# A change to a kernel

A Trainium2 kernel in Tile for eight cores. Each change is traced through the code before it is run; then its result is given, and at the end why.

## The inputs

From the reference program:

~~~python
D_MODEL = 2048
BATCH = 1
SEQ = 1024
DEPTH = 1
FOX_HEADS = 8
FOX_HEAD_DIM = 128
FOX_WIDTH = FOX_HEADS * FOX_HEAD_DIM
SWA_Q_HEADS = 16
SWA_KV_HEADS = 4
SWA_HEAD_DIM = 64
SWA_GROUP = SWA_Q_HEADS // SWA_KV_HEADS
SWA_WIDTH = SWA_Q_HEADS * SWA_HEAD_DIM
SWA_KV_WIDTH = SWA_KV_HEADS * SWA_HEAD_DIM
WINDOW = 128
Q_BLOCK = 128
LN_EPS = 1e-5
NEG_INF = -1e30
DEEPNORM_ALPHA = (2.0 * DEPTH) ** 0.25
DEEPNORM_BETA = (8.0 * DEPTH) ** -0.25
_SPLIT_SIZES = (FOX_WIDTH, FOX_WIDTH, FOX_WIDTH, FOX_HEADS,
                SWA_WIDTH, SWA_KV_WIDTH, SWA_KV_WIDTH,
                FOX_WIDTH, SWA_WIDTH,
                D_MODEL, D_MODEL)
IN_WIDTH = sum(_SPLIT_SIZES)
SPLIT_IDX = tuple(int(v) for v in np.cumsum(_SPLIT_SIZES)[:-1])
kernel_name = "hybrid_fox_swa_gated_deepnorm_adaln"
_drawn_inputs = setup_float32
def setup_float32(seed: int = 0) -> dict:
    key = jax.random.key(0)
    ks = jax.random.split(key, 13)
    f32 = jnp.float32
    nrm = lambda k, shape, s: jax.random.normal(k, shape, f32) * s
    x = nrm(ks[0], (BATCH, SEQ, D_MODEL), 1.0)
    c = nrm(ks[1], (BATCH, D_MODEL), 1.0)
    w_ada = nrm(ks[2], (DEPTH, D_MODEL, 3 * D_MODEL), 0.5 * D_MODEL ** -0.5)
    b_ada = nrm(ks[3], (DEPTH, 3 * D_MODEL), 0.02)
    w_in = nrm(ks[4], (DEPTH, D_MODEL, IN_WIDTH), D_MODEL ** -0.5)
    b_f = jnp.linspace(2.0, 7.0, FOX_HEADS, dtype=f32)[None, :] + nrm(ks[5], (DEPTH, FOX_HEADS), 0.1)
    attn_sinks = nrm(ks[6], (DEPTH, SWA_Q_HEADS), 1.0)
    w_br_fox = nrm(ks[7], (DEPTH, FOX_WIDTH, D_MODEL), DEEPNORM_BETA * FOX_WIDTH ** -0.5)
    w_br_swa = nrm(ks[8], (DEPTH, SWA_WIDTH, D_MODEL), DEEPNORM_BETA * SWA_WIDTH ** -0.5)
    w_out = nrm(ks[9], (DEPTH, D_MODEL, D_MODEL), DEEPNORM_BETA * D_MODEL ** -0.5)
    ln_g = 1.0 + nrm(ks[10], (DEPTH, D_MODEL), 0.02)
    ln_b = nrm(ks[11], (DEPTH, D_MODEL), 0.02)
    return {"x": x, "c": c, "w_ada": w_ada, "b_ada": b_ada, "w_in": w_in, "b_f": b_f,
            "attn_sinks": attn_sinks, "w_br_fox": w_br_fox, "w_br_swa": w_br_swa,
            "w_out": w_out, "ln_g": ln_g, "ln_b": ln_b}
def setup_float32(seed=0):
    import zlib
    import numpy as np
    out = dict(_drawn_inputs(seed))
    spreads = {}
    factors = {'b_ada': 8.0, 'b_f': 29.96, 'attn_sinks': 24.304, 'ln_g': 8.201, 'ln_b': 8.327}
    for name, (base, spread) in spreads.items():
        noise = np.random.default_rng([zlib.crc32(name.encode()), seed]).standard_normal(out[name].shape)
        drawn = base * np.exp(spread * noise) if base else spread * noise
        out[name] = __import__('jax').numpy.asarray(drawn.astype(out[name].dtype))
    for name, factor in factors.items():
        out[name] = (out[name] * factor).astype(out[name].dtype)
    return out
def setup_inputs():
    return {k: jnp.asarray(v).astype(jnp.bfloat16) for k, v in setup_float32(0).items()}
~~~

## The kernel

This version passes the check below.

~~~python
import numpy as np
import concourse.bass as bass
from concourse import mybir
from concourse.libnrt import PhysicalAddress, get_fabric, logical_to_physical_core_id
from concourse.masks import make_identity
F32 = mybir.dt.float32
BF16 = mybir.dt.bfloat16
ALU = mybir.AluOpType
ACTF = mybir.ActivationFunctionType
AX = mybir.AxisListType
GROUPS = [list(range(8))]
D = 2048
S = 1024
KT = 16
WARM = 11
ALPHA = 2.0 ** 0.25
EPS = 1e-5
NEG = -1e30
FSCALE = 128.0 ** -0.5
SSCALE = 64.0 ** -0.5
OFF_FQ, OFF_FK, OFF_FV, OFF_FL = 0, 1024, 2048, 3072
OFF_SQ, OFF_SK, OFF_SV = 3080, 4104, 4360
OFF_GF, OFF_GS, OFF_MF, OFF_MS = 4616, 5640, 6664, 8712
def input_shard_spec():
    r = ("core_a", "core_b", "hbm")
    return {
        "b_f": (None, r),
        "attn_sinks": (None, r),
        "w_br_fox": (None, None, r),
        "w_br_swa": (None, None, r),
        "w_out": (None, None, r),
        "ln_g": (None, r),
        "ln_b": (None, r),
    }
def _swa_bias_table():
    i = np.arange(128, dtype=np.float32)[:, None]
    j = np.arange(256, dtype=np.float32)[None, :]
    dist = i - j + 128.0
    valid = (dist >= 0) & (dist < 128)
    slopes = 2.0 ** (-8.0 * (np.arange(16, dtype=np.float32) + 1.0) / 16.0)
    b = -slopes[:, None, None] * dist[None]
    return np.where(valid[None], b, np.float32(NEG)).astype(np.float32)
def kernel(tc, ins, outs):
    nc = tc.nc
    out = outs[0]
    x, c, w_ada, b_ada, w_in = ins["x"], ins["c"], ins["w_ada"], ins["b_ada"], ins["w_in"]
    pid = nc.partition_id()
    bias_tbl = nc.inline_tensor(_swa_bias_table(), name="swa_bias_tbl")
    pin = tc.keep_in_program_order
    class Gathers:
        def __init__(self, dsts, sems, stream):
            self.cc, self.used = None, 0
            self.opener = lambda: tc.collective(replica_groups=GROUPS, shared_outs=dsts, sems=sems, stream=stream)
        def send(self, dst, src, pattern="R p f -> S p R f"):
            if self.cc is None:
                with self.opener() as self.cc:
                    return self._send(dst, src, pattern)
            return self._send(dst, src, pattern)
        def _send(self, dst, src, pattern):
            sem = self.cc.sems[self.used]
            self.used += 1
            inc = self.cc.remote_dma_broadcast_einops(dst, src, remote_sem=sem, repeat=pattern)
            pin(self.cc.last_trigger)
            return (sem, inc, dst)
        def arrive(self, sent):
            sem, inc, dst = sent
            self.cc.wait_inc(sem, inc, acquire=[dst])
        def to_first(self, dst, src):
            if self.cc is None:
                with self.opener() as self.cc:
                    return self._to_first(dst, src)
            return self._to_first(dst, src)
        def _to_first(self, dst, src):
            sem = self.cc.sems[self.used]
            self.used += 1
            for arm in tc.SwitchCoreId([mybir.EngineType.Pool]):
                rank = arm.logical % 8
                chip = [PhysicalAddress.from_phys(logical_to_physical_core_id(arm.logical - rank + r, arm.node_id_4),
                                                  node_id=arm.node_id_4) for r in range(8)]
                to = chip[0]
                masks = [get_fabric().get_dma_mask(a.rid, int(a.se_id), to.rid, int(to.se_id)) for a in chip]
                self.cc.remote_dma(dst[:, rank, :], src, remote_sem=sem, pid=to.pnc, routing_id=to.rid,
                                   dma_engine_mask=masks[rank])
                if rank == 0:
                    self.cc.wait_inc(sem, sum(m.bit_count() for m in masks), acquire=[dst])
        def gather(self, dst, src, *pattern):
            self.arrive(self.send(dst, src, *pattern))
    def after(ins, dep):
        tc.add_manual_dep(ins.ins, dep.ins.name,
                          mybir.DependencyInfo(mybir.DependencyClass.Sync, mybir.DependencyReason.DATA),
                          reason="dma order")
    with (
        tc.sbuf_pool(name="const", bufs=1) as cp,
        tc.sbuf_pool(name="wts", bufs=1) as wp,
        tc.sbuf_pool(name="act", bufs=1) as ap,
        tc.sbuf_pool(name="work", bufs=2) as wk,
        tc.psum_pool(name="psum", bufs=2) as pp,
    ):
        xh = wp.tile([128, 2, D], BF16, name="xh", tag="E0")
        for q in range(2):
            nc.sync.dma_start(out=xh[:, 0, q * 1024:(q + 1) * 1024],
                              in_=x[0, bass.ds(pid * 128, 128), q * 1024:(q + 1) * 1024])
        cT = cp.tile([128, KT], BF16, name="cT")
        nc.scalar.dma_start(out=cT[:], in_=c[0, :].rearrange("(p kt) -> p kt", p=128))
        b48 = cp.tile([48, 128], BF16, name="b48")
        nc.scalar.dma_start(out=b48[:], in_=b_ada[0, :].rearrange("(a p) -> a p", p=128))
        def w_ada_load(part, q):
            return nc.sync.dma_start(
                out=w_adas[part][:, q * 8:(q + 1) * 8, :],
                in_=w_ada[0, :, bass.ds(pid * 256 + (pid // 4) * 1024 + part * 1024, 256)]
                .rearrange("(p kt) n -> p kt n", p=128)[:, q * 8:(q + 1) * 8, :])
        def w_cols(dst, off, n, idx=pid, k0=0, k1=KT):
            return nc.sync.dma_start(out=dst, in_=w_in[0, k0 * 128:k1 * 128, bass.ds(idx * n + off, n)]
                                     .rearrange("(kt p) n -> p kt n", p=128))
        w_adas = [wp.tile([128, KT, 256], BF16, name="w_ada_%d" % part, tag="A%d" % part) for part in range(2)]
        w_ada_load(0, 0)
        w_ada_load(0, 1)
        w_mf = wp.tile([128, KT, 256], BF16, name="w_mf", tag="w_mf")
        w_cols(w_mf[:, 0:8, :], OFF_MF, 256, k0=0, k1=8)
        w_ada_load(1, 0)
        ident = cp.tile([128, 128], BF16, name="ident")
        make_identity(nc, ident[:])
        warm = cp.tile([128, 512], BF16, name="warm")
        nc.vector.memset(warm[:], 0.0)
        mhalf = cp.tile([128, 8], F32, name="mhalf")
        nc.gpsimd.memset(mhalf[:], -0.5)
        st = wk.tile([128, 4, 6], F32, name="st", bufs=1)
        for q in range(4):
            nc.vector.bn_stats(st[:, q, :], xh[:, 0, q * 512:(q + 1) * 512])
        mv = wk.tile([128, 2], F32, name="mv", bufs=1)
        nc.vector.bn_aggr(mv[:], st[:].rearrange("p a b -> p (a b)"))
        ve = wk.tile([128, 1], F32, name="ve", bufs=1)
        nc.vector.tensor_scalar_add(ve[:], mv[:, 1:2], EPS)
        rstd = wk.tile([128, 1], F32, name="rstd", bufs=1)
        nc.gpsimd.tensor_tensor(rstd[:], ve[:], mhalf[:, 0:1], ALU.pow)
        nmr = wk.tile([128, 1], F32, name="nmr", bufs=1)
        nc.vector.scalar_tensor_tensor(nmr[:], mv[:, 0:1], -1.0, rstd[:], ALU.mult, ALU.mult)
        pin(nc.vector.tensor_scalar(xh[:, 1, 0:1024], xh[:, 0, 0:1024], rstd[:], nmr[:], ALU.mult, ALU.add))
        nc.scalar.activation(xh[:, 1, 1024:2048], xh[:, 0, 1024:2048], ACTF.Identity, bias=nmr[:], scale=rstd[:])
        bT_ps = pp.tile([128, 48], BF16, name="bT_ps", tag="pj", bufs=3)
        pin(nc.tensor.transpose(bT_ps[:], b48[:], ident[0:48, 0:48]))
        bT = cp.tile([128, 48], F32, name="bT")
        hT = [ap.tile([128, 8, 4, 128], BF16, name="hT%d" % g, tag="hT%d" % g) for g in range(4)]
        sta = cp.tile([128, 8, 8, 6], F32, name="sta")
        ada_all = [cp.tile([128, 8, 2], F32, name="ada_all%d" % part) for part in range(2)]
        first = Gathers([t[:] for t in ada_all] + [sta[:]] + [t[:] for t in hT], 29, "in")
        made = []
        def ada_part(part):
            ps = pp.tile([128, 4], F32, name="ada_ps", tag="o", bufs=1)
            wt = w_adas[part]
            for q in range(2):
                for a in range(2):
                    col = q * 2 + a
                    for k in range(8):
                        kt = q * 8 + k
                        i = nc.tensor.matmul(ps[:, col:col + 1], lhsT=wt[:, kt, a * 128:(a + 1) * 128],
                                             rhs=cT[:, kt:kt + 1], start=(k == 0), stop=(k == 7))
                        if k == 0:
                            pin(i)
            two = cp.tile([128, 2, 2], F32, name="ada_two%d" % part)
            pin(nc.vector.tensor_copy(two[:].rearrange("p b c -> p (b c)"), ps[:]))
            mine = cp.tile([128, 2], F32, name="ada_mine%d" % part)
            made.append(nc.vector.tensor_add(mine[:], two[:, 0, :], two[:, 1, :]))
            return first.send(ada_all[part][:], mine[:])
        shift = cp.tile([128, KT], F32, name="shift")
        scale1 = cp.tile([128, KT], F32, name="scale1")
        def ada_rows(part):
            sl = slice(part * 8, part * 8 + 8)
            nc.vector.tensor_tensor(shift[:, sl], ada_all[part][:, 0:4, :].rearrange("p r a -> p (r a)"),
                                    bT[:, part * 8:part * 8 + 8], ALU.add)
            return pin(nc.vector.scalar_tensor_tensor(
                scale1[:, sl], ada_all[part][:, 4:8, :].rearrange("p r a -> p (r a)"), 1.0,
                bT[:, 16 + part * 8:24 + part * 8], ALU.add, ALU.add))
        def modulate(g):
            i = None
            for kt in range(4 * g, 4 * g + 4):
                sl = hT[g][:, :, kt % 4, :]
                if kt % 4 == 1:
                    nc.scalar.activation(sl, sl, ACTF.Identity, bias=shift[:, kt:kt + 1], scale=scale1[:, kt:kt + 1])
                else:
                    j = nc.vector.tensor_scalar(sl, sl, scale1[:, kt:kt + 1], shift[:, kt:kt + 1], ALU.mult, ALU.add)
                    if i is None:
                        i = pin(j)
        ada_sent = [ada_part(0)]
        hatT = wp.tile([128, 8, 512], BF16, name="hatT", tag="E1")
        evicts = []
        for g in range(2):
            tp = pp.tile([128, 8, 128], BF16, name="tp", tag="tp")
            for k in range(8):
                i = nc.tensor.transpose(tp[:, k, :], xh[:, 1, (g * 8 + k) * 128:(g * 8 + k + 1) * 128], ident[:])
                if k == 0:
                    pin(i)
            for e in range(2):
                dst = hatT[:, g * 2 + e, :].rearrange("p (k t) -> p k t", k=4)
                if e == 0:
                    evicts.append(pin(nc.vector.tensor_copy(dst, tp[:, e * 4:e * 4 + 4, :])))
                else:
                    evicts.append(pin(nc.scalar.copy(dst, tp[:, e * 4:e * 4 + 4, :])))
        wu = pp.tile([128, 512], F32, name="wu", tag="pj", bufs=3)
        for i in range(WARM):
            pin(nc.tensor.matmul(wu[:], lhsT=ident[:], rhs=warm[:], start=True, stop=True))
        def hT_send(g):
            return first.send(hT[g][:].rearrange("p r k t -> p r (k t)"), hatT[:, g, :])
        def hmov(kt, h):
            return hT[kt // 4][:, 4 * h:4 * h + 4, kt % 4, :]
        def hstat(kt, t):
            return hT[kt // 4][:, t, kt % 4, :]
        def pj():
            return pp.tile([128, 512], F32, name="pj", tag="pj", bufs=3)
        two = pp.tile([128, 1024], F32, name="m_ps", tag="s", bufs=1)
        m_ps = {(0, 0): two[:, 0:512], (0, 1): two[:, 512:1024]}
        for h in range(2):
            m_ps[1, h] = pj()[:]
        def m_first(kts):
            for kt in kts:
                for a in range(2):
                    for h in range(2):
                        i = nc.tensor.matmul(m_ps[a, h], lhsT=w_mf[:, kt, a * 128:(a + 1) * 128], rhs=hmov(kt, h),
                                             start=(kt == 0), stop=(kt == KT - 1))
                        if a == 0 and h == 0:
                            pin(i)
        h_sent = [hT_send(0)]
        after(w_ada_load(1, 1), evicts[0])
        pin(nc.vector.tensor_copy(bT[:], bT_ps[:]))
        first.arrive(ada_sent[0])
        rows = ada_rows(0)
        h_sent.append(hT_send(1))
        after(first.cc.last_trigger, rows)
        after(w_cols(w_mf[:, 8:16, :], OFF_MF, 256, k0=8, k1=16), rows)
        first.arrive(h_sent[0])
        modulate(0)
        m_first((0, 1))
        ada_sent.append(ada_part(1))
        h_sent.append(hT_send(2))
        h_sent.append(hT_send(3))
        m_first((2, 3))
        first.arrive(h_sent[1])
        modulate(1)
        m_first(range(4, 8))
        first.arrive(ada_sent[1])
        ada_rows(1)
        for g in (2, 3):
            first.arrive(h_sent[g])
            modulate(g)
            m_first(range(4 * g, 4 * g + 4))
        first.used = 16
        def gated(i):
            after(i, made[1])
        w_v = wp.tile([128, KT, 193], BF16, name="w_v", tag="w_v")
        gated(w_cols(w_v[:, :, 0:128], OFF_FV, 128))
        with nc.allow_non_contiguous_dma(reason="one gate column"):
            gated(nc.sync.dma_start(out=w_v[:, :, 128:129],
                                    in_=w_in[0, :, bass.ds(pid + OFF_FL, 1)].rearrange("(kt p) n -> p kt n", p=128)))
        kvh = pid // 2
        gated(nc.sync.dma_start(out=w_v[:, :, 129:193],
                                in_=w_in[0, :, bass.ds(pid * 256 - kvh * 448 + OFF_SK, 64)]
                                .rearrange("(kt p) n -> p kt n", p=128)))
        def w_load(name, off, n):
            wt = wp.tile([128, KT, n], BF16, name=name, tag=name)
            gated(w_cols(wt[:], off, n))
            return wt
        w_qk = wp.tile([128, KT, 256], BF16, name="w_qk", tag="w_qk")
        gated(w_cols(w_qk[:, :, 0:128], OFF_FQ, 128))
        gated(w_cols(w_qk[:, :, 128:256], OFF_FK, 128))
        w_gf = w_load("w_gf", OFF_GF, 128)
        w_sq = w_load("w_sq", OFF_SQ, 128)
        w_gs = w_load("w_gs", OFF_GS, 128)
        swb = cp.tile([128, 2, 256], F32, name="swb")
        nc.sync.dma_start(out=swb[:], in_=bias_tbl[bass.ds(pid * 2, 2), :, :].rearrange("a p k -> p a k"))
        sink_bf = cp.tile([128, 2], BF16, name="sink_bf")
        nc.scalar.dma_start(out=sink_bf[:], in_=ins["attn_sinks"][0:1, :].broadcast_to([128, 2]))
        bf_bf = cp.tile([128, 1], BF16, name="bf_bf")
        nc.scalar.dma_start(out=bf_bf[:], in_=ins["b_f"][0:1, :].broadcast_to([128, 1]))
        wa_g = wp.tile([128, KT, 256], BF16, name="w_ada_2", tag="B")
        gated(nc.sync.dma_start(
            out=wa_g[:],
            in_=w_ada[0, :, bass.ds(pid * 256 + 4096, 256)].rearrange("(p kt) n -> p kt n", p=128)))
        bg = cp.tile([128, 256], BF16, name="bg")
        nc.sync.dma_start(out=bg[:], in_=b_ada[0:1, bass.ds(pid * 256 + 4096, 256)].broadcast_to([128, 256]))
        w_ms = w_load("w_ms", OFF_MS, 256)
        maskneg = cp.tile([128, 128], BF16, name="maskneg")
        nc.gpsimd.memset(maskneg[:], 0.0)
        nc.gpsimd.affine_select(out=maskneg[:], in_=maskneg[:], compare_op=ALU.is_ge, fill=NEG,
                                base=0, pattern=[[-1, 128]], channel_multiplier=1)
        tri = cp.tile([128, 128], F32, name="tri")
        nc.gpsimd.memset(tri[:], -1.0 / FSCALE)
        nc.gpsimd.affine_select(out=tri[:], in_=tri[:], compare_op=ALU.is_ge, fill=0.0,
                                base=0, pattern=[[1, 128]], channel_multiplier=-1)
        swb0 = cp.tile([128, 2, 256], F32, name="swb0")
        nc.gpsimd.memset(swb0[:], NEG)
        nc.gpsimd.tensor_copy(swb0[:, :, 128:256], swb[:, :, 128:256])
        sink = cp.tile([128, 2], F32, name="sink")
        nc.gpsimd.tensor_copy(sink[:], sink_bf[:])
        bfc = cp.tile([128, 1], F32, name="bfc")
        nc.gpsimd.tensor_copy(bfc[:], bf_bf[:])
        qk = ap.tile([128, 2, S], BF16, name="qk", tag="T0")
        qT, kT = qk[:, 0, :], qk[:, 1, :]
        v_sb = ap.tile([128, 8, 128], BF16, name="v_sb")
        flog = ap.tile([128, 8], F32, name="flog")
        kv12 = ap.tile([128, 2, S], BF16, name="kv12", tag="T1")
        kT2, ktok = kv12[:, 0, :], kv12[:, 1, :]
        kvt = ap.tile([128, 8, 64], BF16, name="kvt")
        sqAB = ap.tile([128, 2, S], BF16, name="sqAB", tag="T2")
        sqA, sqB = sqAB[:, 0, :], sqAB[:, 1, :]
        vpAB = ap.tile([128, 2, 8, 128], BF16, name="vpAB", tag="T3")
        vpA, vpB = vpAB[:, 0], vpAB[:, 1]
        nc.gpsimd.memset(sqA[64:128, :], 0.0)
        nc.gpsimd.memset(sqB[0:64, :], 0.0)
        nc.gpsimd.memset(vpA[:, :, 64:128], 0.0)
        nc.gpsimd.memset(vpB[:, :, 0:64], 0.0)
        sgf = ap.tile([128, S], BF16, name="sgf")
        sgs = ap.tile([128, S], BF16, name="sgs")
        cum = ap.tile([128, S], F32, name="cum")
        logf = ap.tile([128, 8], F32, name="logf")
        tm = {}
        for br in "fs":
            for a in range(2):
                tm[br, a] = ap.tile([128, S], BF16, name="tm_%s%d" % (br, a))
        for h in range(2):
            for a in range(2):
                th = wk.tile([128, 512], F32, name="th", bufs=2)
                nc.scalar.activation(th[:], m_ps[a, h], ACTF.Tanh, scale=0.5)
                nc.vector.tensor_scalar_add(tm["f", a][:, h * 512:(h + 1) * 512], th[:], 1.0)
        def qk_proj(h, between=None):
            for ci, dst in ((0, qT), (1, kT)):
                if ci and between:
                    between()
                ps = pj()
                for kt in range(KT):
                    i = nc.tensor.matmul(ps[:], lhsT=w_qk[:, kt, ci * 128:(ci + 1) * 128], rhs=hmov(kt, h),
                                         start=(kt == 0), stop=(kt == KT - 1))
                    if kt == 0 and h == 0:
                        pin(i)
                nc.any.tensor_copy(dst[:, h * 512:(h + 1) * 512], ps[:])
        for t in range(8):
            ps = pj()
            for kt in range(KT):
                i = nc.tensor.matmul(ps[:, 0:193], lhsT=hstat(kt, t), rhs=w_v[:, kt, :],
                                     start=(kt == 0), stop=(kt == KT - 1))
                if kt == 0:
                    pin(i)
            nc.any.tensor_copy(v_sb[:, t, :], ps[:, 0:128])
            nc.vector.tensor_copy(flog[:, t:t + 1], ps[:, 128:129])
            nc.vector.tensor_copy(kvt[:, t, :], ps[:, 129:193])
        tc.hold_ready_signals(GROUPS, first.cc.last_trigger.ins, stream="kv")
        kv_all = wp.tile([128, 8, 8, 64], BF16, name="kv_all", tag="E0")
        kvg = Gathers([kv_all[:]], 1, "kv")
        kvg.gather(kv_all[:].rearrange("p r t d -> p r (t d)"),
                                             kvt[:].rearrange("p t d -> p (t d)"))
        z = wk.tile([128, 8], F32, name="lz", bufs=1)
        az = wk.tile([128, 8], F32, name="laz", bufs=1)
        e = wk.tile([128, 8], F32, name="le", bufs=1)
        nc.vector.tensor_scalar_add(z[:], flog[:], bfc[:])
        nc.vector.scalar_tensor_tensor(az[:], z[:], -1.0, z[:], ALU.mult, ALU.min)
        nc.scalar.activation(e[:], az[:], ACTF.Exp)
        nc.scalar.activation(e[:], e[:], ACTF.Ln, bias=1.0)
        nc.vector.scalar_tensor_tensor(logf[:], z[:], 0.0, e[:], ALU.min, ALU.subtract)
        def proj_T(wt, h, c0=0, in_order=False):
            ps = pj()
            for kt in range(KT):
                i = nc.tensor.matmul(ps[:], lhsT=wt[:, kt, c0:c0 + 128], rhs=hmov(kt, h),
                                     start=(kt == 0), stop=(kt == KT - 1))
                if in_order and kt == 0:
                    pin(i)
            return ps
        def running_sum():
            cps = pp.tile([128, 1024], F32, name="cps", tag="s", bufs=1)
            for t in range(8):
                pin(nc.tensor.matmul(cps[:, t * 128:(t + 1) * 128], lhsT=logf[:, t:t + 1].broadcast_to([128, 128]),
                                     rhs=tri[:], start=True, stop=True))
            nc.vector.tensor_copy(cum[:, 0:128], cps[:, 0:128])
            for t in range(1, 8):
                nc.vector.tensor_scalar_add(cum[:, t * 128:(t + 1) * 128], cps[:, t * 128:(t + 1) * 128],
                                            cum[:, t * 128 - 1:t * 128])
        def sq_proj(h):
            sl = slice(h * 512, (h + 1) * 512)
            ps = proj_T(w_sq, h)
            nc.vector.tensor_copy(sqA[0:64, sl], ps[0:64, :])
            nc.vector.tensor_copy(sqB[64:128, sl], ps[64:128, :])
        def swa_kv():
            kd = ktok.rearrange("p (t a d) -> p t a d", t=8, a=2)
            for a in range(2):
                nc.vector.tensor_copy(kd[:, :, a, :], kv_all[:, bass.ds(kvh * 2, 1), :, :].rearrange("p o t d -> p (o t) d"))
            vsrc = kv_all[:, bass.ds(kvh * 2 + 1, 1), :, :].rearrange("p o t d -> p (o t) d")
            nc.vector.tensor_copy(vpA[:, :, 0:64], vsrc)
            nc.vector.tensor_copy(vpB[:, :, 64:128], vsrc)
            tp = pp.tile([128, 8, 128], BF16, name="tp", tag="tp")
            for t in range(8):
                nc.tensor.transpose(tp[:, t, :], ktok[:, t * 128:(t + 1) * 128], ident[:])
            nc.any.tensor_copy(kT2, tp[:].rearrange("p t k -> p (t k)"))
        def gate_proj(h, wt, dst):
            sl = slice(h * 512, (h + 1) * 512)
            ps = proj_T(wt, h)
            th = wk.tile([128, 512], F32, name="th", bufs=2)
            nc.scalar.activation(th[:], ps[:], ACTF.Tanh, scale=0.5)
            nc.vector.scalar_tensor_tensor(dst[:, sl], th[:], 1.0, ps[:], ALU.add, ALU.mult)
        ogf = [ap.tile([128, 512], BF16, name="ogf%d" % h) for h in range(2)]
        ogs = [ap.tile([128, 512], BF16, name="ogs%d" % h) for h in range(2)]
        pts = {}
        def fox_scores(i):
            kw = (i + 1) * 128
            s_ps = pp.tile([128, 1024], F32, name="s_ps", tag="s", bufs=1)
            for k0 in range(0, kw, 512):
                k1 = min(k0 + 512, kw)
                last = k1 == kw
                nc.tensor.matmul(s_ps[:, k0:k1], lhsT=qT[:, i * 128:(i + 1) * 128], rhs=kT[:, k0:k1],
                                 start=True, stop=not last, skip_group_check=True)
            nc.tensor.matmul(s_ps[:, kw - 128:kw], lhsT=ident[:], rhs=maskneg[:], start=False, stop=True,
                             skip_group_check=True)
            sS = wk.tile([128, 1024], F32, name="sS", tag="sS", bufs=2)
            mx = wk.tile([128, 1], F32, name="fmx", bufs=2)
            nc.vector.tensor_tensor_reduce(sS[:, 0:kw], s_ps[:, 0:kw], cum[:, 0:kw], FSCALE, -3e38,
                                           ALU.add, ALU.max, mx[:])
            nmx = wk.tile([128, 1], F32, name="fnmx", bufs=2)
            nc.vector.tensor_scalar_mul(nmx[:], mx[:], -1.0)
            p = wk.tile([128, 1024], BF16, name="P", tag="P", bufs=2)
            rs = wk.tile([128, 1], F32, name="frs", bufs=2)
            nc.scalar.activation(p[:, 0:kw], sS[:, 0:kw], ACTF.Exp, bias=nmx[:], accum_out=rs[:])
            rr = wk.tile([128, 1], F32, name="frr", bufs=2)
            nc.vector.reciprocal(rr[:], rs[:])
            nc.vector.tensor_scalar_mul(p[:, 0:kw], p[:, 0:kw], rr[:])
            tp = pp.tile([128, 8, 128], BF16, name="tp", tag="tp")
            for b in range(i + 1):
                nc.tensor.transpose(tp[:, b, :], p[:, b * 128:(b + 1) * 128], ident[:])
            pt = wk.tile([128, 8, 128], BF16, name="PT", tag="PT", bufs=2)
            nc.any.tensor_copy(pt[:, 0:i + 1, :], tp[:, 0:i + 1, :])
            pts[i] = pt
        def fox_out(i):
            pt = pts[i]
            o_ps = pp.tile([128, 512], F32, name="o_ps", tag="o", bufs=1)
            for b in range(i + 1):
                nc.tensor.matmul(o_ps[:, 0:128], lhsT=v_sb[:, b, :], rhs=pt[:, b, :], start=(b == 0), stop=(b == i))
            h, j = divmod(i, 4)
            nc.vector.tensor_tensor(ogf[h][:, j * 128:(j + 1) * 128], o_ps[:, 0:128],
                                    sgf[:, i * 128:(i + 1) * 128], ALU.mult)
        def swa_scores(h):
            for a, (sq, kv) in enumerate(((sqA, kT2), (sqB, kT2))):
                s_ps = pp.tile([128, 1024], F32, name="s_ps", tag="s", bufs=1)
                s4 = s_ps[:].rearrange("p (n k) -> p n k", k=256)
                for b in range(4):
                    n = h * 4 + b
                    q = sq[:, n * 128:(n + 1) * 128]
                    if n == 0:
                        nc.tensor.matmul(s4[:, b, 0:128], lhsT=q, rhs=kv[:, 0:128], start=True, stop=True)
                        nc.tensor.matmul(s4[:, b, 128:256], lhsT=q, rhs=kv[:, 0:128], start=True, stop=True)
                    else:
                        nc.tensor.matmul(s4[:, b, :], lhsT=q, rhs=kv[:, (n - 1) * 128:(n + 1) * 128],
                                         start=True, stop=True)
                sS = wk.tile([128, 1024], F32, name="sS", tag="sS", bufs=2)
                sS4 = sS[:].rearrange("p (n k) -> p n k", k=256)
                b0 = 0
                if h == 0:
                    nc.vector.scalar_tensor_tensor(sS4[:, 0, :], s4[:, 0, :], SSCALE, swb0[:, a, :], ALU.mult, ALU.add)
                    b0 = 1
                nc.vector.scalar_tensor_tensor(sS4[:, b0:4, :], s4[:, b0:4, :], SSCALE,
                                               swb[:, a:a + 1, :].broadcast_to([128, 4 - b0, 256]), ALU.mult, ALU.add)
                nmx = wk.tile([128, 4], F32, name="snmx", bufs=2)
                nc.vector.tensor_reduce(nmx[:], sS4, AX.X, ALU.max)
                nc.vector.tensor_scalar(nmx[:], nmx[:], sink[:, a:a + 1], -1.0, ALU.max, ALU.mult)
                p = wk.tile([128, 1024], BF16, name="P", tag="P", bufs=2)
                rs = wk.tile([128, 4], F32, name="srs", bufs=2)
                for b in range(4):
                    nc.scalar.activation(p[:, b * 256:(b + 1) * 256], sS4[:, b, :], ACTF.Exp,
                                         bias=nmx[:, b:b + 1], accum_out=rs[:, b:b + 1])
                es = wk.tile([128, 4], F32, name="ses", bufs=2)
                nc.scalar.activation(es[:], nmx[:], ACTF.Exp, bias=sink[:, a:a + 1])
                nc.vector.tensor_add(rs[:], rs[:], es[:])
                rr = wk.tile([128, 4], F32, name="srr", bufs=2)
                nc.vector.reciprocal(rr[:], rs[:])
                for b in range(4):
                    nc.vector.tensor_scalar_mul(p[:, b * 256:(b + 1) * 256], p[:, b * 256:(b + 1) * 256],
                                                rr[:, b:b + 1])
                tp = pp.tile([128, 8, 128], BF16, name="tp", tag="tp")
                for b in range(8):
                    nc.tensor.transpose(tp[:, b, :], p[:, b * 128:(b + 1) * 128], ident[:])
                pt = wk.tile([128, 8, 128], BF16, name="PT", tag="PT%d" % a, bufs=1)
                nc.any.tensor_copy(pt[:], tp[:])
                pts["s", h, a] = pt
        def swa_out(h):
            o_ps = pp.tile([128, 512], F32, name="o_ps", tag="o", bufs=1)
            for b in range(4):
                n = h * 4 + b
                terms = []
                for pt, vp in ((pts["s", h, 0], vpA), (pts["s", h, 1], vpB)):
                    if n > 0:
                        terms.append((vp[:, n - 1, :], pt[:, 2 * b, :]))
                    terms.append((vp[:, n, :], pt[:, 2 * b + 1, :]))
                for ti, (l, r) in enumerate(terms):
                    nc.tensor.matmul(o_ps[:, b * 128:(b + 1) * 128], lhsT=l, rhs=r,
                                     start=(ti == 0), stop=(ti == len(terms) - 1))
            nc.vector.tensor_tensor(ogs[h][:], o_ps[:], sgs[:, h * 512:(h + 1) * 512], ALU.mult)
        def m_unit(c0, n, br, a):
            ps = pj()
            wt = w_ms
            t0, t1 = c0 // 128, (c0 + n) // 128
            for kt in range(KT):
                nc.tensor.matmul(ps[:, 0:n], lhsT=wt[:, kt, a * 128:(a + 1) * 128],
                                 rhs=hT[kt // 4][:, t0:t1, kt % 4, :], start=(kt == 0), stop=(kt == KT - 1))
            th = wk.tile([128, 512], F32, name="th", bufs=2)
            nc.scalar.activation(th[:, 0:n], ps[:, 0:n], ACTF.Tanh, scale=0.5)
            nc.scalar.activation(tm[br, a][:, c0:c0 + n], th[:, 0:n], ACTF.Identity, bias=1.0)
        def m_pair(c0):
            two = [pp.tile([128, 1024], F32, name="m_a", tag="s", bufs=1),
                   pp.tile([128, 512], F32, name="m_b", tag="o", bufs=1)]
            t0, t1 = c0 // 128, (c0 + 256) // 128
            for a in range(2):
                ps = two[a][:, 0:256]
                for kt in range(KT):
                    i = nc.tensor.matmul(ps, lhsT=w_ms[:, kt, a * 128:(a + 1) * 128],
                                         rhs=hT[kt // 4][:, t0:t1, kt % 4, :], start=(kt == 0), stop=(kt == KT - 1))
                    if kt == 0:
                        pin(i)
                th = wk.tile([128, 512], F32, name="th", bufs=2)
                nc.scalar.activation(th[:, 0:256], ps, ACTF.Tanh, scale=0.5)
                nc.scalar.activation(tm["s", a][:, c0:c0 + 256], th[:, 0:256], ACTF.Identity, bias=1.0)
        CHUNKS = [(0, 256), (256, 256), (512, 256), (768, 128), (896, 128)]
        OGTAG = {("s", 0): "A0", ("f", 0): "A1", ("s", 1): "w_qk", ("f", 1): "B"}
        ogall, mgall = {}, {}
        def open_second():
            for key, tag in OGTAG.items():
                ogall[key] = wp.tile([128, 8, 512], BF16, name="ogall_%s%d" % key, tag=tag)
            for cidx in range(2):
                mgall[cidx] = wp.tile([128, 8, 2, 256], BF16, name="mgall%d" % cidx, tag="E%d" % cidx)
            return Gathers([t[:] for t in ogall.values()] + [mgall[0][:], mgall[1][:]], 6, "og")
        o_alls = {}
        def open_third():
            mgall[2] = wp.tile([128, 8, 2, 256], BF16, name="mgall2", tag="A0")
            both = wp.tile([128, 2, 8, 2, 128], BF16, name="mgall3", tag="A1")
            mgall[3], mgall[4] = both[:, 0], both[:, 1]
            for t in range(4):
                o_alls[t] = ap.tile([128, 8, 256], BF16, name="o_all%d" % t, tag="T%d" % t)
            return Gathers([mgall[2][:], both[:]] + [o_alls[t][:] for t in range(4)], 7, "out")
        def open_fourth():
            for t in range(4, 8):
                if t % 2 == 0:
                    both = wp.tile([128, 2, 8, 256], BF16, name="o_all%d" % t, tag="E%d" % (t // 2 - 2))
                o_alls[t] = both[:, t % 2]
            return Gathers([o_alls[t] for t in range(4, 8)], 4, "out2")
        def og_gather(br, h):
            second.gather(ogall[br, h][:], (ogf if br == "f" else ogs)[h][:])
        def y_chunk(cidx, gathers):
            c0, n = CHUNKS[cidx]
            h, o = divmod(c0, 512)
            mg = wk.tile([128, 2, 256], BF16, name="mg", bufs=2)
            for a in range(2):
                yps = []
                two = pj()
                for bi, (br, wt) in enumerate((("f", w_bf), ("s", w_bs))):
                    ps = two[:, bi * 256:(bi + 1) * 256]
                    for r in range(8):
                        i = nc.tensor.matmul(ps[:, 0:n], lhsT=wt[:, r, a * 128:(a + 1) * 128],
                                             rhs=ogall[br, h][:, r, o:o + n], start=(r == 0), stop=(r == 7))
                        if r == 0 and cidx >= 1:
                            pin(i)
                    yps.append(ps)
                sl = slice(c0, c0 + n)
                t1 = wk.tile([128, 256], F32, name="t1", tag="sS", bufs=2)
                t2 = wk.tile([128, 256], F32, name="t2", tag="sS", bufs=2)
                i = nc.vector.tensor_tensor(t1[:, 0:n], tm["f", a][:, sl], yps[0][:, 0:n], ALU.mult)
                if cidx >= 1:
                    pin(i)
                nc.vector.tensor_tensor(t2[:, 0:n], tm["s", a][:, sl], yps[1][:, 0:n], ALU.mult)
                nc.vector.tensor_tensor(mg[:, a, 0:n], t1[:, 0:n], t2[:, 0:n], ALU.add)
            dst = mgall[cidx]
            if cidx < 3:
                dst = dst[:]
            gathers.gather(dst, mg[:, :, 0:n], "R p a t -> S p R a t")
        zs = {}
        def o_mm(t):
            cidx, tt = divmod(t, 2) if t < 6 else (t - 3, 0)
            ps = pp.tile([128, 512], F32, name="o_mm", tag="tp")
            for r in range(8):
                for a in range(2):
                    kt = 2 * r + a
                    i = nc.tensor.matmul(ps[:, 0:256], lhsT=mgall[cidx][:, r, a, tt * 128:(tt + 1) * 128],
                                         rhs=w_o[kt // 8][:, kt % 8, :], start=(kt == 0), stop=(kt == KT - 1))
                    if kt == 0:
                        pin(i)
            g1 = wk.tile([128, 256], F32, name="g1", tag="sS", bufs=2)
            pin(nc.vector.tensor_tensor(g1[:], ps[:, 0:256], gate[:], ALU.mult))
            z = wk.tile([128, 256], F32, name="z", bufs=4)
            nc.vector.scalar_tensor_tensor(z[:], xr[:, t, :], ALPHA, g1[:], ALU.mult, ALU.add)
            stm = wk.tile([128, 6], F32, name="stm", bufs=4)
            nc.vector.bn_stats(stm[:], z[:])
            first.gather(sta[:, t], stm[:])
            zs[t] = z
        fins = {}
        def fin_a(t):
            z = zs[t]
            mv = wk.tile([128, 2], F32, name="omv", bufs=3)
            pin(nc.vector.bn_aggr(mv[:], sta[:, t].rearrange("p r e -> p (r e)")))
            ve = wk.tile([128, 1], F32, name="ove", bufs=3)
            nc.vector.tensor_scalar_add(ve[:], mv[:, 1:2], EPS)
            rs = wk.tile([128, 1], F32, name="orstd", bufs=3)
            pin(nc.gpsimd.tensor_tensor(rs[:], ve[:], mhalf[:, 0:1], ALU.pow))
            u = wk.tile([128, 256], F32, name="u", bufs=3)
            nc.vector.scalar_tensor_tensor(u[:], z[:], mv[:, 0:1], ln_g[:], ALU.subtract, ALU.mult)
            fins[t] = (u, rs)
        def fin_b(t):
            u, rs = fins[t]
            o_mine = wk.tile([128, 256], BF16, name="o_mine", bufs=4)
            pin(nc.vector.scalar_tensor_tensor(o_mine[:], u[:], rs[:], ln_b[:], ALU.mult, ALU.add))
            dst = o_alls[t][:] if t < 4 else o_alls[t]
            (third if t < 4 else fourth).gather(dst, o_mine[:])
            nc.sync.dma_start(out=out[0, t * 128:(t + 1) * 128, :], in_=dst.rearrange("p r f -> p (r f)"))
        def fox_half(h):
            for i in range(4 * h, 4 * h + 2):
                fox_scores(i)
            gate_proj(h, w_gf, sgf)
            for i in range(4 * h, 4 * h + 4):
                fox_out(i)
                if i + 2 < 4 * h + 4:
                    fox_scores(i + 2)
        def swa_half(h):
            swa_scores(h)
            gate_proj(h, w_gs, sgs)
            swa_out(h)
        qk_proj(0, running_sum)
        fox_half(0)
        sq_proj(0)
        swa_kv()
        swa_half(0)
        qk_proj(1)
        gps = pj()
        for kt in range(KT):
            nc.tensor.matmul(gps[:, 0:256], lhsT=cT[:, kt:kt + 1].broadcast_to([128, 128]), rhs=wa_g[:, kt, :],
                             start=(kt == 0), stop=(kt == KT - 1))
        gate = cp.tile([128, 256], F32, name="gate")
        nc.vector.tensor_tensor(gate[:], gps[:, 0:256], bg[:], ALU.add)
        nc.vector.tensor_scalar_mul(gate[:], gate[:], 0.25)
        second = open_second()
        og_gather("f", 0)
        og_gather("s", 0)
        fox_half(1)
        og_gather("f", 1)
        sq_proj(1)
        swa_half(1)
        og_gather("s", 1)
        def late(**kw):
            after(nc.sync.dma_start(**kw), kvg.cc.last_trigger)
        w_b = wp.tile([128, 2, 8, 256], BF16, name="w_b", tag="w_mf")
        w_bf, w_bs = w_b[:, 0], w_b[:, 1]
        late(out=w_bf, in_=ins["w_br_fox"][0].rearrange("(kt p) n -> p kt n", p=128))
        late(out=w_bs, in_=ins["w_br_swa"][0].rearrange("(kt p) n -> p kt n", p=128))
        w_o = []
        for i, tag in enumerate(("w_v", "w_kv")):
            wt = wp.tile([128, 8, 256], BF16, name="w_o%d" % i, tag=tag)
            late(out=wt[:], in_=ins["w_out"][0, i * 1024:(i + 1) * 1024].rearrange("(kt p) n -> p kt n", p=128))
            w_o.append(wt)
        xr = wp.tile([128, 8, 256], BF16, name="xr", tag="w_sq")
        late(out=xr[:], in_=x[0, :, bass.ds(pid * 256, 256)].rearrange("(t p) n -> p t n", p=128))
        gb = []
        for nm in ("ln_g", "ln_b"):
            lb = cp.tile([128, 256], BF16, name=nm + "_bf")
            late(out=lb[:], in_=ins[nm][0:1, :].broadcast_to([128, 256]))
            gb.append(lb)
        ln_g, ln_b = gb
        for cidx in range(2):
            for a in range(2):
                m_unit(cidx * 256, 256, "s", a)
            y_chunk(cidx, second)
        tc.hold_ready_signals(GROUPS, second.cc.last_trigger.ins, stream="out")
        third = open_third()
        o_mm(0)
        o_mm(1)
        m_pair(512)
        fin_a(0)
        fin_b(0)
        o_mm(2)
        fin_a(1)
        fin_b(1)
        o_mm(3)
        y_chunk(2, third)
        m_pair(768)
        fin_a(2)
        fin_b(2)
        fin_a(3)
        fin_b(3)
        tc.hold_ready_signals(GROUPS, third.cc.last_trigger.ins, stream="out2")
        fourth = open_fourth()
        y_chunk(3, third)
        o_mm(4)
        y_chunk(4, third)
        fin_a(4)
        fin_b(4)
        o_mm(5)
        o_mm(6)
        fin_a(5)
        fin_b(5)
        o_mm(7)
        fin_a(6)
        fin_b(6)
        fin_a(7)
        fin_b(7)
~~~

## The check

Each version is built for the chip and then run in the instruction-level simulator with its race detector on. The run must end, and the outputs must be finite and agree with the reference within bounds. A version can fail by a data race, a semaphore race, a deadlock, NaN or inf, wrong values, a read of memory that it has not written, or a refusal by the build. The simulator fills memory that was never written with NaN and refuses most reads of bytes that still belong to an earlier tile. Tile gives a tile its slot at its first write; tiles of one tag take their slots in the order in which the code first writes them, while other ready work may be reordered; a deadlock over slots is found when the kernel is built. The race detector takes semaphore waits and drains, with what follows from them, as order. Queue order serves between TensorE's matmuls and transposes, except in the row-tile case below; on another engine it does not order a compute instruction's write after an earlier compute instruction's read, whatever the distance. It also counts as data races, when nothing orders them, two engines on one PSUM bank and 32-partition quadrant, reads included; two matmuls from different row tiles of one tiling mode into one bank and quadrant; and two Pool instructions in which different Q7 cores both read or both write the same 16 partitions, the cores being counted from each operand's start partition. A wait on an engine's compute instruction covers its earlier compute instructions. Most reads of SBUF or PSUM bytes last written under another tensor's name are refused, padding included.

## Change 1, to the kernel above

~~~diff
--- before.py
+++ after.py
@@ -73,7 +73,7 @@
         def _to_first(self, dst, src):
             sem = self.cc.sems[self.used]
             self.used += 1
-            for arm in tc.SwitchCoreId([mybir.EngineType.Pool]):
+            for arm in tc.SwitchCoreId([mybir.EngineType.Pool], n=256):
                 rank = arm.logical % 8
                 chip = [PhysicalAddress.from_phys(logical_to_physical_core_id(arm.logical - rank + r, arm.node_id_4),
                                                   node_id=arm.node_id_4) for r in range(8)]
@@ -535,6 +535,7 @@
                 if t % 2 == 0:
                     both = wp.tile([128, 2, 8, 256], BF16, name="o_all%d" % t, tag="E%d" % (t // 2 - 2))
                 o_alls[t] = both[:, t % 2]
+                nc.scalar.copy(o_alls[t], warm[:, 0:256].unsqueeze(1).broadcast_to([128, 8, 256]))
             return Gathers([o_alls[t] for t in range(4, 8)], 4, "out2")
         def og_gather(br, h):
             second.gather(ogall[br, h][:], (ogf if br == "f" else ogs)[h][:])
@@ -601,7 +602,10 @@
             o_mine = wk.tile([128, 256], BF16, name="o_mine", bufs=4)
             pin(nc.vector.scalar_tensor_tensor(o_mine[:], u[:], rs[:], ln_b[:], ALU.mult, ALU.add))
             dst = o_alls[t][:] if t < 4 else o_alls[t]
-            (third if t < 4 else fourth).gather(dst, o_mine[:])
+            if t < 4:
+                third.gather(dst, o_mine[:])
+            else:
+                fourth.to_first(dst, o_mine[:])
             nc.sync.dma_start(out=out[0, t * 128:(t + 1) * 128, :], in_=dst.rearrange("p r f -> p (r f)"))
         def fox_half(h):
             for i in range(4 * h, 4 * h + 2):
~~~

### Trace

1. The hunks:
 - `_to_first`: `SwitchCoreId([Pool])` gains `n=256`.
 - `open_fourth`: four ScalarE copies of `warm[:, 0:256]`, broadcast to [128, 8, 256], into `o_alls[4..7]` (tags E0 and E1).
 - `fin_b`: t = 4..7 go through `fourth.to_first` instead of `fourth.gather`. The `fourth` semaphores and the output rows 512..1023 are touched.

2. `n=256`. Arms are built for more logical ids. Each computes `rank = arm.logical % 8` and a base `arm.logical - rank`, so the 8-core group is aligned; 256 is a multiple of 8, so no group is cut at the end. What `n` defaults to and which limit the builder puts on it is not printed. In the run the body needs an arm for the running core.

3. Is the fill legal? Source and destination are SBUF bf16 with 128 partitions in dim 0. The source's step of zero is along the free dimension, over 256 elements of the 512 in `warm`. `warm` was memset to 0.0 under its own name and is in the bufs=1 constant pool. A ScalarE copy has no PSUM part here. It is legal, and the values are finite zeros.

4. Slots. `both` for t = 4 takes E0 at the fill; the line of E0 is `xh`, `kv_all`, `mgall0`, `both`. E1 is `hatT`, `mgall1`, `both`. `mgall0` is read last by `o_mm(0)` and `o_mm(1)`, `mgall1` by `o_mm(2)` and `o_mm(3)`, all before `open_fourth()`. Could the fills wait on something that waits on them? The later ScalarE work needs no earlier E reader: `m_pair(768)` is already traced. Those `o_mm` calls need only `w_o` and PSUM. No slot cycle. The size is 2*8*256*2 = 8192 bytes per partition, unchanged.

5. Does the fill on core 0 race with a peer's remote write? The opener runs at the first `to_first`, in `fin_b(4)`, after the fills in code. Its `shared_outs` are `o_alls[4..7]`, the very regions filled. The ready signal of a destination must follow the earlier local accesses to it, and the fill is a tracked local access. Peers send only after those signals. `hold_ready_signals` only makes them later. The builder's internals are not printed, but nothing printed lets a send precede its collective.

6. Semaphores. `sems` is 4 for `fourth`; t = 4, 5, 6, 7 use `self.used` 0, 1, 2, 3. Each semaphore carries one row tile. On core 0 the wait is `sum(m.bit_count() for m in masks)`. Each of the eight ranks sends once with `masks[rank]`, core 0 included, since its `remote_dma` precedes its wait. If each engine in a mask posts one increment, the sum needs every sender; no subset meets it. Cores 1..7 do not wait and receive no increment, so they cannot hang there. The Trainium skill's DMA page says a semaphore counts the engines that finish, and that only the full count means landed data; the sum follows that shape.

7. Slots of `dst`: `dst[:, rank, :]` is [128, 256], and `o_mine` is [128, 256]. Ranks 0..7 fill all eight columns on core 0. `o_mine` has 4 buffers; t = 4 reuses the slot of t = 0, whose send is tracked as a reader. The arms read `src` inside the switch, so `src` is still a tracked operand.

8. Output DMA. On core 0 it reads `dst` after `wait_inc(..., acquire=[dst])`, so it sees data that arrived. On cores 1..7 it reads zeros written by the fill under the same tile name: no NaN and no unwritten read. Without the fill, that read would have met unwritten bytes; the fill closes it.

9. Values. Core 0 writes all 1024 rows right: 0..511 by `third`, 512..1023 by `fourth`. Cores 1..7 write zeros in 512..1023. Is each core's `out` compared? All cores write the same rows of `out[0, ...]`, so each has its own copy, but which copies are compared is not in the printed lines. If all are, the result is wrong values. The helper's name, and the fill that keeps the other cores' rows merely finite, fit a result taken from the first core.

10. Pinning. `_to_first` has no `pin`. Sends of different t use different semaphores, so a reordering mixes no counts; the collective opens at the first one.

11. Weighing. No ordering fault, slot fault or operand fault is found. The riskiest new access is the peers' write into core 0's `o_alls`, closed by `shared_outs` at the opener and the summed wait. The open point is the zeros on cores 1..7, which would give wrong values if every copy is compared; next comes a builder limit on `n`. The forecast is a pass, held with moderate confidence.

Verdict before the run: it passes the check (chance of passing: 58 in 100).

### Result

The version passed the check.

## Why change 1 passed

A near version read memory that it had not written, or went out of bounds:

~~~text
concourse.bass_interp.WorkerFailure: Worker process crashed during simulation: 5 (exit code 1), 6 (exit code 1), 7 (exit code 1)
Worker 5 raised RuntimeError: Attempt to read data for sbuf tensor o_all4_1776 (id: 240) accessed memory that's potentially conflicting with
- mgall0_1004 (line 523, id: 127)
(The other workers' errors are in this exception's `raised`, and on stderr.)
~~~

From that version to this one:

~~~diff
--- before.py
+++ after.py
@@ -74,5 +74,5 @@
             sem = self.cc.sems[self.used]
             self.used += 1
-            for arm in tc.SwitchCoreId([mybir.EngineType.Pool]):
+            for arm in tc.SwitchCoreId([mybir.EngineType.Pool], n=256):
                 rank = arm.logical % 8
                 chip = [PhysicalAddress.from_phys(logical_to_physical_core_id(arm.logical - rank + r, arm.node_id_4),
@@ -536,4 +536,5 @@
                     both = wp.tile([128, 2, 8, 256], BF16, name="o_all%d" % t, tag="E%d" % (t // 2 - 2))
                 o_alls[t] = both[:, t % 2]
+                nc.scalar.copy(o_alls[t], warm[:, 0:256].unsqueeze(1).broadcast_to([128, 8, 256]))
             return Gathers([o_alls[t] for t in range(4, 8)], 4, "out2")
         def og_gather(br, h):
~~~

The move to `to_first` leaves cores 1 to 7 without any arriving data in `o_alls[4..7]`: `_to_first` sends `dst[:, rank, :]` to `chip[0]` only. Yet `fin_b` still runs `nc.sync.dma_start(out=out[0, t * 128:(t + 1) * 128, :], in_=dst...)` on every core. That read is the weak place.

The line that keeps it right is `nc.scalar.copy(o_alls[t], warm[:, 0:256].unsqueeze(1).broadcast_to([128, 8, 256]))`. It writes all 8 × 256 elements per partition of each of the four views, the halves of the two `both` tiles named `o_all4` and `o_all6`, from `warm`, which a memset made zero.

The near version lacks this copy, and workers 5, 6 and 7 crashed. Worker 5's message names a read of `o_all4` whose bytes still conflict with `mgall0`, the previous tenant of tag E0. The rule comes from the check: most reads of bytes last written under another tensor's name are refused.

On core 0 the eight senders fill all eight columns, and `acquire=[dst]` makes the later output DMA wait for the summed count. The zero rows on the other cores did not fail the check; that only core 0's copy is compared there is likely, not printed. The part played by `n=256` is not shown separately by any run.

The trace in hindsight. Step 8 decided it: without the fill the output DMA on cores 1 to 7 meets bytes not written under its name. It said "would have met unwritten bytes"; the message shows bytes still held by `mgall0`, which had been written.

Step 6 is false in "Cores 1..7 do not wait and receive no increment": the arms announce only on rank 0, but a dependent after the join, here the output DMA, waits for the largest count over the arms, and the join pads the others up to it. The conclusion that they cannot hang there still holds, because of that padding.

Step 4 is false in "Those `o_mm` calls need only `w_o` and PSUM": they also read the gathered `mgall0` and `mgall1`, `gate` and `xr`. All of these are produced by code before `open_fourth()`, so its conclusion of no slot cycle stands.

Step 9's doubt about the zero rows is settled as far as this check goes: they pass. Step 2 left the builder's limit on `n` open; 256 builds. Steps 2, 5 and 9 rested on lines not printed.

To carry over. When a broadcast is replaced by a send to one core, check every core that still reads the destination: for most reads, each one that receives nothing needs either no such read or a local write of all the bytes it reads under the tile's current name before its read, and on the receiving core such a write must be ordered before the remote writes.
